# A change to a kernel

A Trainium2 kernel in Tile for eight cores. Each change is traced through the code before it is run; then its result is given, and at the end why.

## The inputs

From the reference program:

~~~python
D_MODEL = 1024
BATCH = 1
SEQ = 512
DEPTH = 2
N_MIXERS = 2
N_A = (DEPTH + 1) // 2
N_B = DEPTH // 2
HG_HEAD_DIM = 128
HG_HEADS = D_MODEL // HG_HEAD_DIM
HG_DIM = HG_HEADS * HG_HEAD_DIM
HG_CHUNK = 64
D_INNER = 2 * D_MODEL
SSM_HEAD_DIM = 64
SSM_HEADS = D_INNER // SSM_HEAD_DIM
SSM_GROUPS = 8
SSM_HPG = SSM_HEADS // SSM_GROUPS
SSM_STATE = 128
SSM_CONV = 5
SSD_CHUNK = 128
GN = SSM_GROUPS * SSM_STATE
CONV_DIM = D_INNER + 2 * GN
B_PROJ = 2 * D_INNER + 2 * GN + 2 * SSM_HEADS
D_FF = ((8 * D_MODEL // 3 + 255) // 256) * 256
FFN_CONV = 3
EPS = 1e-6
kernel_name = "hgrn2_mamba2_convglu_bidir_hybrid"
_first_inputs = setup_float32
_narrow_inputs = setup_float32
~~~

The reference program's inputs, by name, type and shape, before any split over the cores:

~~~text
x: bfloat16 [1, 512, 1024]
norm1_w: bfloat16 [2, 1024]
norm2_w: bfloat16 [2, 1024]
a_w_in: bfloat16 [1, 1024, 5120]
a_lb_logits: bfloat16 [3, 1024]
a_norm_w: bfloat16 [1, 128]
a_w_out: bfloat16 [1, 1024, 1024]
b_w_in: bfloat16 [1, 1024, 6208]
b_conv_w: bfloat16 [1, 5, 4096]
b_conv_b: bfloat16 [1, 4096]
b_dt_bias: bfloat16 [1, 2, 32]
b_a_log: bfloat16 [1, 2, 32]
b_d_skip: bfloat16 [1, 32]
b_norm_w: bfloat16 [1, 2048]
b_w_out: bfloat16 [1, 2048, 1024]
ffn_w_in: bfloat16 [2, 1024, 5632]
ffn_conv_w: bfloat16 [2, 3, 2816]
ffn_conv_b: bfloat16 [2, 2816]
ffn_w_out: bfloat16 [2, 2816, 1024]
final_norm_w: bfloat16 [1024]
~~~

## The kernel

This version passes the check below. Parts that the changes do not touch are left out, as marked.

~~~python
import numpy as np
import ml_dtypes
from concourse import mybir
import concourse.bass as bass
BF = mybir.dt.bfloat16
F32 = mybir.dt.float32
U16 = mybir.dt.uint16
ACT = mybir.ActivationFunctionType
ALU = mybir.AluOpType
G8 = [list(range(8))]
EIGHT = ("core_a", "core_b", "hbm")
EPS = 1e-6
T = 512
TL = 64
KD = 8
def input_shard_spec():
    return {
        "x": (None, EIGHT, None),
        "ffn_conv_w": (None, None, EIGHT),
        "ffn_conv_b": (None, EIGHT),
        "b_norm_w": (None, EIGHT),
    }
def _const_mats():
    p = np.arange(128)[:, None]
    t = np.arange(128)[None, :]
    mats = []
    for d in range(2):
        for h in (64, 32, 16):
            o = t // (2 * h) * (2 * h)
            second = (t - o) >= h
            if d == 0:
                m = np.where(second, (p >= o + h) & (p <= t), (p > t) & (p <= o + h - 1))
            else:
                m = np.where(second, (p >= o + h) & (p < t), (p >= t) & (p <= o + h - 1))
            mats.append(m.astype(np.float32))
        o = t // 16 * 16
        if d == 0:
            b = ((p >= o) & (p <= t)).astype(np.float32) - ((p >= o) & (p <= o + 7))
        else:
            b = ((p >= t) & (p <= o + 15)).astype(np.float32) - ((p >= o + 8) & (p <= o + 15))
        mats += [b, -b]
        if d == 0:
            mats += [(p <= t).astype(np.float32), (p > t).astype(np.float32)]
        else:
            mats += [(p >= t).astype(np.float32), (p < t).astype(np.float32)]
    mats.append((p == t).astype(np.float32))
    c = np.stack(mats, axis=1).astype(ml_dtypes.bfloat16)
    same = (p // 16) == (t // 16)
    mk = np.stack([same & (p <= t), same & (p >= t)], axis=1).astype(np.uint16)
    return np.ascontiguousarray(c), np.ascontiguousarray(mk)
def kernel(tc, ins, outs):
    nc = tc.nc
    V, S, PE, GP, SY = nc.vector, nc.scalar, nc.tensor, nc.gpsimd, nc.sync
    cm, mk = _const_mats()
    cm_d = nc.inline_tensor(cm, name="constmats")
    mk_d = nc.inline_tensor(mk, name="masks16")
    SYNC = mybir.DependencyInfo(mybir.DependencyClass.Sync, mybir.DependencyReason.DATA)
    ENG = mybir.EngineType
    def gate(dma, inst):
        if inst is not None:
            tc.add_manual_dep(dma.ins, inst.ins.name, SYNC, reason="dma window")
        return dma
    def table(name):
        S.preload_act_table_set(name)
    LNEXP, EXPTANH, SILU = "natural_log_exp_and_others", "exp_and_others", "silu_and_others"
    with tc.sbuf_pool(name="sb", bufs=1) as sb, tc.sbuf_pool(name="wk", bufs=2) as wk, \
         tc.psum_pool(name="ps", bufs=8) as ps, \
         tc.manual_schedule(engines={ENG.PE, ENG.Activation, ENG.DVE, ENG.Pool, ENG.SP}):
        def bank(dtype=F32, cols=512, parts=128):
            return ps.tile([parts, cols], dtype, name="bank", tag="bank")
        def rot(shape, dtype, tag):
            small = shape[-1] < 256 and len(shape) == 2
            t = ("sm", 3) if small else (("tf", 7) if dtype == F32 else ("tb", 6))
            return wk.tile(shape, dtype, name=tag, tag=t[0], bufs=t[1])
        xs = sb.tile([64, 1024], BF, name="xs", tag="xs")
        SY.dma_start(out=xs[:], in_=ins["x"][0])
        table(LNEXP)
        pid = SY.partition_id()
        st0 = sb.tile([16, 128], BF, name="st0")
        st1 = sb.tile([32, 128], BF, name="st1")
        st2 = sb.tile([8, 352], BF, name="st2")
        st3 = sb.tile([6, 512], BF, name="st3")
        cmat = sb.tile([128, 15, 128], BF, name="cmat")
        masks = sb.tile([128, 2, 128], U16, name="masks")
        S.dma_start(out=cmat[:, 14], in_=cm_d[:, 14])
        S.dma_start(out=st0[:], in_=ins["norm1_w"].rearrange("l (k p) -> (l k) p", p=128))
        wAo = sb.tile([128, KD, 1024], BF, name="wAo", tag="tBo")
        ident = cmat[:, 14]
        wA = sb.tile([128, KD, 5, 128], BF, name="wA", tag="t12")
        def load_wA(s, after, k0=0, k1=8):
            gate(SY.dma_start(out=wA[:, k0:k1, s], in_=ins["a_w_in"][0, k0 * 128:k1 * 128, bass.ds(pid * 128 + s * 1024, 128)].rearrange("(k p) n -> p k n", p=128)), after)
        load_wA(1, None)
        load_wA(2, None, 0, 6)
        SY.dma_start(out=st1[26:29], in_=ins["a_lb_logits"][:, bass.ds(pid * 128, 128)])
        SY.dma_start(out=st1[0:16], in_=ins["norm2_w"].rearrange("l (k p) -> (l k) p", p=128))
        SY.dma_start(out=st1[16:24], in_=ins["final_norm_w"].rearrange("(k p) -> k p", p=128))
        SY.dma_start(out=st1[24:26], in_=ins["b_norm_w"].rearrange("o (k p) -> (o k) p", p=128))
        SY.dma_start(out=st1[29:30], in_=ins["a_norm_w"][:, :])
        ones = sb.tile([128, 128], BF, name="ones")
        V.memset(ones[:], 1.0)
        zeros = sb.tile([128, 128], BF, name="zeros")
        V.memset(zeros[:], 0.0)
        epsc = sb.tile([128, 1], F32, name="epsc")
        V.memset(epsc[:], EPS)
        cols = sb.tile([128, 64], F32, name="cols")
        hT = sb.tile([128, KD, TL], F32, name="hT")
        uT = sb.tile([128, KD, T], BF, name="uT")
        rsA = sb.tile([128, 8, TL], F32, name="rsA")
        ush = sb.tile([128, KD, TL], BF, name="ush")
        sq = sb.tile([128, KD, TL], BF, name="sq")
        V.memset(sq[:], 0.0)
        wz = sq[:].rearrange("p k t -> p (k t)")
        uTr = uT[:].rearrange("p k (r t) -> p k r t", r=8)
        rsF = rsA[:].rearrange("p r t -> p (r t)")
        def fill(n):
            p = bank()
            for _ in range(n):
                PE.matmul(p[:], lhsT=ones[:], rhs=cmat[:, 0:4].rearrange("p a b -> p (a b)"), start=True, stop=True)
        def make_hw(eng, wofs, a, b):
            eng.tensor_tensor(hw[:, a:b], hT[:, a:b], cols[:, wofs + a:wofs + b].unsqueeze(2).to_broadcast([128, b - a, TL]), ALU.mult)
        def weighted(p, k, i, wofs):
            V.scalar_tensor_tensor(out=ush[:, k], in0=p[:, i * TL:(i + 1) * TL], scalar=cols[:, wofs + k:wofs + k + 1], in1=hw[:, k], op0=ALU.mult, op1=ALU.add)
        def send_h(wofs, piece, pre):
            with tc.collective(replica_groups=G8, shared_outs=[uT[:], rsA[:]], sems=5) as cc:
                ssp = bank()
                def stat(q):
                    for k in (2 * q, 2 * q + 1):
                        PE.matmul(ssp[:, :TL], lhsT=ones[:], rhs=sq[:, k], start=(k == 0), stop=(k == KD - 1))
                for q in range(4):
                    sl = slice(2 * q, 2 * q + 2)
                    p = piece(q)
                    if wofs != 24:
                        for i in range(2):
                            weighted(p, 2 * q + i, i, wofs)
                    src = resid(p, q)
                    if wofs == 24:
                        V.tensor_tensor(ush[:, sl], src, cols[:, wofs + 2 * q:wofs + 2 * q + 2].unsqueeze(2).to_broadcast([128, 2, TL]), ALU.mult)
                    lastsq = S.activation(sq[:, sl], src, ACT.Square)
                    inc = 0
                    for k in (2 * q, 2 * q + 1):
                        inc += cc.remote_dma_broadcast_einops(uTr[:, k], ush[:, k], remote_sem=cc.sems[q], repeat="R p t -> S p R t")
                    cc.wait_inc(cc.sems[q], inc, acquire=[uT[:, sl]])
                    if q > 1:
                        stat(q - 2)
                pre()
                stat(2)
                stat(3)
                lnv = rot([128, TL], F32, "lnv")
                S.activation(lnv[:], ssp[:, :TL], ACT.Ln, scale=1.0 / 1024, bias=epsc[:])
                rstd = rot([128, TL], F32, "rstd")
                last = S.activation(rstd[:], lnv[:], ACT.Exp, scale=-0.5)
                inc = cc.remote_dma_broadcast_einops(rsA[:], rstd[:], remote_sem=cc.sems[4], repeat="R p t -> S p R t")
                cc.wait_inc(cc.sems[4], inc, acquire=[rsA[:]])
            return last, lastsq
        def rs_tok(pool):
            r = pool.tile([128, 2, 4], F32, name="rsT")
            dg = rot([128, T], F32, "dg")
            dgv = dg[:].rearrange("p (z t) -> p z t", z=4)
            V.tensor_tensor(dgv, rsF.rearrange("p (z t) -> p z t", z=4), ident.unsqueeze(1).to_broadcast([128, 4, 128]), ALU.mult)
            V.tensor_reduce(out=r[:, 0], in_=dgv, axis=mybir.AxisListType.X, op=ALU.add)
            V.tensor_scalar(out=r[:, 1], in0=r[:, 0], scalar1=0.5, scalar2=None, op0=ALU.mult)
            return r
        def in_proj(p, w, ks, n=128):
            for k in ks:
                mm = PE.matmul(p[0:n], lhsT=w(k), rhs=uT[:, k], start=(k == 0), stop=(k == KD - 1))
            return mm
        def out_mm(p, lhs_of, rhs_list, d, mid=None):
            n = len(rhs_list)
            d_ = d % (p.shape[-1] // TL)
            o = p[:, d_ * TL:(d_ + 1) * TL]
            for i, (np_, r) in enumerate(rhs_list):
                if mid and i == n - 8:
                    mid()
                mm = PE.matmul(o, lhsT=lhs_of(i, np_, d), rhs=r, start=(i == 0), stop=(i == n - 1))
            return mm
        def resid(p, q):
            sl = slice(2 * q, 2 * q + 2)
            V.tensor_tensor(hT[:, sl], p[:, 0:128].rearrange("p (k t) -> p k t", k=2), hT[:, sl], ALU.add)
            return hT[:, sl]
        def resid_part(p, q0):
            h = hT[:, q0:q0 + 4].rearrange("p k t -> p (k t)")
            return V.tensor_tensor(h, p[:, 0:256], h, ALU.add)
        wFo = sb.tile([128, 8, 3, 1024], BF, name="wFo")
        wF = {}
        def load_wF(l, after, between=lambda: None):
            wF[l] = sb.tile([128, KD, 704], BF, name="wF%d" % l, tag="wF")
            for s in range(2):
                for hh in range(2):
                    gate(SY.dma_start(out=wF[l][:, hh * 4:hh * 4 + 4, s * 352:(s + 1) * 352],
                                      in_=ins["ffn_w_in"][l, hh * 512:(hh + 1) * 512, bass.ds(pid * 352 + s * 2816, 352)].rearrange("(k p) n -> p k n", p=128)), after)
                    between()
        def load_wAo(after, between):
            for a, b in ((0, 2), (2, 4), (4, 6), (6, 8)):
                gate(SY.dma_start(out=wAo[:, a:b], in_=ins["a_w_out"][0, a * 128:b * 128].rearrange("(k p) n -> p k n", p=128)), after)
                between()
        def load_wFo(l, j, after, hhs=range(4)):
            n = 128 if j < 2 else 96
            src = ins["ffn_w_out"][l].rearrange("(r c) n -> c r n", r=8)[j * 128:j * 128 + n]
            for hh in hhs:
                gate(SY.dma_start(out=wFo[0:n, 2 * hh:2 * hh + 2, j], in_=src[:, 2 * hh:2 * hh + 2]), after)
        def load_wFo1(l, j, r, after):
            src = ins["ffn_w_out"][l].rearrange("(r c) n -> c r n", r=8)[j * 128:j * 128 + 128]
            gate(SY.dma_start(out=wFo[:, r, j], in_=src[:, r]), after)
        def load_wFo2(l, half, after, rs_=(0, 4)):
            src = ins["ffn_w_out"][l].rearrange("(r c) n -> c r n", r=8)[256:352]
            cs = slice(512 * half, 512 * half + 512)
            for r in rs_:
                gate(SY.dma_start(out=wFo[0:96, r:r + 4, 2, cs], in_=src[:, r:r + 4, cs]), after)
        wl = {}
        def load_wB(part, after, k0=0, k1=8):
            if part == 0:
                wl["B"] = sb.tile([128, KD, 768], BF, name="wB", tag="t12")
            wB = wl["B"]
            bw = ins["b_w_in"][0]
            for (dst, n, off, mul, a) in ((512, 128, 4096, 128, 0), (640, 128, 5120, 128, 1), (256, 256, 2048, 256, 2), (0, 256, 0, 256, 2)):
                if a == part:
                    gate(SY.dma_start(out=wB[:, k0:k1, dst:dst + n], in_=bw[k0 * 128:k1 * 128, bass.ds(pid * mul + off, n)].rearrange("(k p) n -> p k n", p=128)), after)
        def load_wBo(after):
            wBo = wl["Bo"] = sb.tile([128, 8, 2, 1024], BF, name="wBo", tag="tBo")
            src = ins["b_w_out"][0].rearrange("(r j p) n -> p r j n", r=8, j=2)
            for r in range(8):
                gate(SY.dma_start(out=wBo[:, r], in_=src[:, r]), after)
        warm = bank()
        for _ in range(7):
            PE.matmul(warm[:], lhsT=zeros[:], rhs=wz, start=True, stop=True)
        cp = tc.sbuf_pool(name="la", bufs=1, reuse_waits="tile")
        cur = cp.__enter__()
        xsn = cur.tile([64, 2, 1024], BF, name="xsn", tag="t80")
        xsq, xn = xsn[:, 0], xsn[:, 1]
        x1 = sb.tile([64, 4], F32, name="x1")
        S.activation(xsq[:, 0:512], xs[:, 0:512], ACT.Square, scale=1.0 / 32, accum_out=x1[:, 1:2])
        V.tensor_tensor_reduce(out=xsq[:, 512:1024], in0=xs[:, 512:1024], in1=xs[:, 512:1024], scale=1.0 / 1024, scalar=EPS, op0=ALU.mult, op1=ALU.add, accum_out=x1[:, 2:3])
        S.activation(x1[:, 3:4], x1[:, 1:2], ACT.Ln, bias=x1[:, 2:3])
        S.activation(x1[:, 0:1], x1[:, 3:4], ACT.Exp, scale=-0.5)
        colp = bank(BF, 64)
        PE.transpose(colp[:, 0:16], st0[:], ident[0:16, 0:16])
        PE.matmul(warm[:, 0:360], lhsT=zeros[:], rhs=wz[:, 0:360], start=True, stop=True)
        KL, ABT = [], []
        for d in range(2):
            kl = cur.tile([128, 3, T], BF, name="Kl%d" % d, tag="s4%d" % d)
            GP.memset(kl[:, 2], 0.0)
            ab = cur.tile([128, 4, 128], BF, name="attB%d" % d)
            GP.memset(ab[:], 0.0)
            KL.append(kl)
            ABT.append(ab)
        with tc.collective(replica_groups=G8, shared_outs=[uT[:]], sems=4) as cc:
            def norm_x(a, b):
                V.tensor_scalar(out=xn[:, a:b], in0=xs[:, a:b], scalar1=x1[:, 0:1], scalar2=None, op0=ALU.mult)
            norm_x(0, 256)
            V.tensor_copy(cols[:, 0:16], colp[:, 0:16])
            norm_x(256, 512)
            for q in range(4):
                sl = slice(2 * q, 2 * q + 2)
                if q == 1:
                    norm_x(512, 1024)
                xp = bank(BF, 128)
                for k in range(2):
                    PE.transpose(xp[:, k * TL:(k + 1) * TL], xn[:, (2 * q + k) * 128:(2 * q + k + 1) * 128], ident[0:64, 0:64])
                V.tensor_tensor(ush[:, sl], xp[:].rearrange("p (k t) -> p k t", k=2), cols[:, 2 * q:2 * q + 2].unsqueeze(2).to_broadcast([128, 2, TL]), ALU.mult)
                inc = 0
                for k in (2 * q, 2 * q + 1):
                    inc += cc.remote_dma_broadcast_einops(uTr[:, k], ush[:, k], remote_sem=cc.sems[q], repeat="R p t -> S p R t")
                cc.wait_inc(cc.sems[q], inc, acquire=[uT[:, sl]])
        xp = bank(BF, 512)
        for k in range(KD):
            PE.transpose(xp[:, k * TL:(k + 1) * TL], xs[:, k * 128:(k + 1) * 128], ident[0:64, 0:64])
        for _ in range(3):
            PE.matmul(warm[:], lhsT=zeros[:], rhs=wz, start=True, stop=True)
        hw = sb.tile([128, KD, TL], F32, name="hw", tag="xs")
        for a, b in ((0, 3), (3, 6), (6, 8)):
            g0 = S.copy(hT[:, a:b].rearrange("p k t -> p (k t)"), xp[:, a * TL:b * TL])
        bcb = sb.tile([1, 512], BF, name="bcb")
        dtb = sb.tile([128, 8], BF, name="dtb")
        alog = sb.tile([128, 8], BF, name="alog")
        dsk = sb.tile([128, 4], BF, name="dsk")
        cv = ((0, 256, 0, 256), (256, 384, 2048, 128), (384, 512, 3072, 128))
        small = [lambda: SY.dma_start(out=st2[0:6], in_=ins["ffn_conv_w"].rearrange("l k c -> (l k) c")),
                 lambda: SY.dma_start(out=st2[6:8], in_=ins["ffn_conv_b"][:, :])]
        for (a, b, off, mul) in cv:
            small.append(lambda a=a, b=b, off=off, mul=mul: SY.dma_start(out=st3[0:5, a:b], in_=ins["b_conv_w"][0, :, bass.ds(pid * mul + off, b - a)]))
        for (a, b, off, mul) in cv:
            small.append(lambda a=a, b=b, off=off, mul=mul: SY.dma_start(out=bcb[:, a:b], in_=ins["b_conv_b"][:, bass.ds(pid * mul + off, b - a)]))
        for (a, b, off, mul) in cv:
            small.append(lambda a=a, b=b, off=off, mul=mul: SY.dma_start(out=st3[5:6, a:b], in_=ins["b_conv_b"][:, bass.ds(pid * mul + off, b - a)]))
        wdt = sb.tile([128, KD, 8], BF, name="wdt")
        for i in range(2):
            small.append(lambda i=i: SY.dma_start(out=wdt[:, :, 4 * i:4 * i + 4], in_=ins["b_w_in"][0, :, bass.ds(pid * 4 + 6144 + 32 * i, 4)].rearrange("(k p) n -> p k n", p=128)))
        small.append(lambda: SY.dma_start(out=dsk[:], in_=ins["b_d_skip"][0, bass.ds(pid * 4, 4)].partition_broadcast(128)))
        for d in range(2):
            small.append(lambda d=d: SY.dma_start(out=dtb[:, d * 4:d * 4 + 4], in_=ins["b_dt_bias"][0, d, bass.ds(pid * 4, 4)].partition_broadcast(128)))
            small.append(lambda d=d: SY.dma_start(out=alog[:, d * 4:d * 4 + 4], in_=ins["b_a_log"][0, d, bass.ds(pid * 4, 4)].partition_broadcast(128)))
        small.reverse()
        def some(n):
            for _ in range(n):
                if small:
                    small.pop()()
        load_wA(2, g0, 6, 8)
        load_wA(0, g0)
        some(1)
        SY.dma_start(out=cmat[:, 0:7], in_=cm_d[:, 0:7])
        load_wA(3, g0)
        some(2)
        load_wA(4, g0)
        some(1)
        SY.dma_start(out=cmat[:, 7:14], in_=cm_d[:, 7:14])
        SY.dma_start(out=masks[:], in_=mk_d[:])
        load_wAo(None, lambda: some(2))
        load_wF(0, None, lambda: some(2))
        load_wFo(0, 0, None, range(3))
        vtok = cur.tile([128, 4, 128], BF, name="vtok")
        ogn = cur.tile([128, 8, TL], BF, name="ogn")
        oall = cur.tile([128, 8, TL], BF, name="oall")
        lfT, kk, E, pf, lfs, ee = [], [], [], [], [], []
        w_a = lambda s: (lambda k: wA[:, k, s])
        def expneg(p, cap=float(2.0 ** 60)):
            e = rot([128, T], F32, "ge")
            S.activation(e[:], p[:], ACT.Exp, scale=-1.0)
            V.tensor_scalar(out=e[:], in0=e[:], scalar1=cap, scalar2=None, op0=ALU.min)
            return e
        def sigmoid_of(e):
            l = rot([128, T], F32, "gl")
            S.activation(l[:], e[:], ACT.Ln, bias=1.0)
            sg = rot([128, T], F32, "sg")
            S.activation(sg[:], l[:], ACT.Exp, scale=-1.0)
            return sg
        gb = []
        def f2(d):
            a = rot([128, T], F32, "gla")
            S.activation(a[:], ee[d][:], ACT.Ln, scale=lb, bias=1.0)
            b = rot([128, T], F32, "glb")
            S.activation(b[:], ee[d][:], ACT.Ln, bias=1.0)
            gb.append(b)
            lf = rot([128, T], BF, "glf")
            V.tensor_tensor(lf[:], a[:], b[:], ALU.subtract)
            lfs.append(lf)
        def f3(d):
            tp = bank(BF)
            for I in range(4):
                PE.transpose(tp[:, I * 128:(I + 1) * 128], lfs[d][:, I * 128:(I + 1) * 128], ident)
            lt = cur.tile([128, 4, 128], BF, name="lfT%d" % d)
            V.tensor_copy(lt[:].rearrange("p a b -> p (a b)"), tp[:])
            lfT.append(lt)
        def k_of(d):
            tk = rot([128, T], F32, "tk")
            S.activation(tk[:], gb[d][:], ACT.Exp, scale=-1.0)
            kt = cur.tile([128, T], BF, name="kk%d" % d)
            V.tensor_scalar(out=kt[:], in0=tk[:], scalar1=lbr[:, 3:4], scalar2=lbr[:, 2:3], op0=ALU.mult, op1=ALU.add)
            kk.append(kt)
        def decay(d, m):
            if len(E) == d:
                E.append(cur.tile([128, 7, T], BF, name="E%d" % d, tag="t8%d" % d))
            c0 = bank()
            for I in range(4):
                PE.matmul(c0[:, I * 128:(I + 1) * 128], lhsT=lfT[d][:, I], rhs=cmat[:, 7 * d + m], start=True, stop=True)
            S.activation(E[d][:, m], c0[:], ACT.Exp)
        MORD = (6, 5, 0, 1, 2, 4, 3)
        hs = (64, 32, 16)
        Ql = [cur.tile([128, 3, T], BF, name="Ql%d" % d, tag="s3%d" % d) for d in range(2)]
        Kl = KL
        Qb, Kb, Qf, Kf, Kx = ([cur.tile([128, 3 if n == "Kx" else 4, 128], BF, name="%s%d" % (n, d)) for d in range(2)] for n in ("Qb", "Kb", "Qf", "Kf", "Kx"))
        def scaled(d, m):
            ev = E[d][:, m]
            fl = lambda t: t[:].rearrange("p a b -> p (a b)")
            if m == 6:
                V.tensor_tensor(fl(Kf[d]), kk[d][:], ev, ALU.mult)
            elif m == 5:
                V.tensor_tensor(fl(Qf[d]), qT[:], ev, ALU.mult)
                td = 127 if d == 0 else 0
                Dt = cur.tile([128, 4], F32, name="Dt%d" % d)
                V.tensor_copy(Dt[:], ev.rearrange("p (i t) -> p i t", i=4)[:, :, td])
                kf, kx = Kf[d], Kx[d]
                if d == 0:
                    seq = ((0, kf[:, 0], 1), (2, kf[:, 1], 2), (1, kx[:, 0], 2))
                else:
                    seq = ((0, kf[:, 3], 2), (2, kf[:, 2], 1), (1, kx[:, 0], 1))
                for (o, src, di) in seq:
                    V.tensor_scalar(out=kx[:, o], in0=src, scalar1=Dt[:, di:di + 1], scalar2=None, op0=ALU.mult)
            elif m < 3:
                h = hs[m]
                v5 = lambda ap: ap.rearrange("p (i b x h) -> p i b x h", i=4, x=2, h=h)
                x_q, x_k = (1, 0) if d == 0 else (0, 1)
                V.tensor_tensor(v5(Ql[d][:, m])[:, :, :, x_q], v5(qT[:])[:, :, :, x_q], v5(ev)[:, :, :, x_q], ALU.mult)
                V.tensor_tensor(v5(Kl[d][:, m])[:, :, :, x_k], v5(kk[d][:])[:, :, :, x_k], v5(ev)[:, :, :, x_k], ALU.mult)
            elif m == 4:
                (V if d else GP).tensor_tensor(fl(Kb[d]), kk[d][:], ev, ALU.mult)
            else:
                GP.tensor_tensor(fl(Qb[d]), qT[:], ev, ALU.mult)
        attA = cur.tile([128, 4, T], BF, name="attA", tag="attA")
        pa = []
        def att_off(d):
            for J in range(4):
                if d == 0:
                    pa.append(bank())
                    PE.matmul(pa[J][:, J * 128:(J + 1) * 128], lhsT=zeros[:], rhs=ones[:], start=True, stop=True)
                p = pa[J]
                for I in range(4):
                    if I == J or (I > J) != (d == 0):
                        continue
                    if abs(I - J) == 1:
                        kq = Kf[d][:, J]
                    elif (I, J) in ((2, 0), (1, 3)):
                        kq = Kx[d][:, 0]
                    elif (I, J) in ((3, 0), (0, 3)):
                        kq = Kx[d][:, 1]
                    else:
                        kq = Kx[d][:, 2]
                    PE.matmul(p[:, I * 128:(I + 1) * 128], lhsT=kq, rhs=Qf[d][:, I], start=True, stop=True)
        def att_lev(d, li, J):
            p = pa[J]
            h = hs[li]
            for b in range(64 // h):
                o = b * 2 * h
                c = J * 128 + o
                if d == 0:
                    PE.matmul(p[o:o + h, c + h:c + 2 * h], lhsT=Kl[0][:, li, c:c + h], rhs=Ql[0][:, li, c + h:c + 2 * h], start=True, stop=True)
                elif h > 16:
                    PE.matmul(p[o + h:o + 2 * h, c:c + h], lhsT=Kl[1][:, li, c + h:c + 2 * h], rhs=Ql[1][:, li, c:c + h], start=True, stop=True)
                else:
                    PE.matmul(p[o:o + 2 * h, c:c + h], lhsT=Kl[1][:, li, c:c + 2 * h], rhs=Ql[1][:, li, c:c + h], start=True, stop=True)
        def att_bot(d):
            pb = bank()
            for I in range(4):
                PE.matmul(pb[:, I * 128:(I + 1) * 128], lhsT=Kb[d][:, I], rhs=Qb[d][:, I], start=True, stop=True)
            return pb
        def att_pred(d, pb):
            V.copy_predicated(ABT[d][:], masks[:, d].unsqueeze(1).to_broadcast([128, 4, 128]), pb[:].rearrange("p (a b) -> p a b", a=4))
        with tc.collective(replica_groups=G8, shared_outs=[oall[:]], sems=1) as cc:
            lbr = cur.tile([128, 4], F32, name="lbr")
            lb = lbr[:, 1:2]
            def lower_bound():
# ... lines 431 to 433 left out
                lbm = cur.tile([128, 4], F32, name="lbm")
# ... lines 435 to 437 left out
                lbe = cur.tile([128, 4], F32, name="lbe")
# ... lines 439 to 455 left out
            def vproj(i):
                for k in range(KD):
                    PE.matmul(pv[:, i * 128:(i + 1) * 128], lhsT=uT[:, k, i * 128:(i + 1) * 128], rhs=wA[:, k, 3], start=(k == 0), stop=(k == KD - 1))
# ... lines 459 to 475 left out
            qT = cur.tile([128, T], BF, name="qT")
# ... lines 477 to 508 left out
            H = [slice(0, 256), slice(256, 512)]
            for hh in range(2):
                for J in range(4):
                    if J % 2 == 0:
                        S.copy(attA[:, J, H[hh]], pa[J][:, H[hh]])
                    else:
                        V.tensor_copy(attA[:, J, H[hh]], pa[J][:, H[hh]])
                if hh == 0:
# ... lines 517 to 520 left out
            gsn = cur.tile([128, T], BF, name="gsn")
# ... lines 522 to 552 left out
            ccol = sb.tile([128, 48], F32, name="ccol")
# ... lines 554 to 556 left out
            cbh = sb.tile([128, 4], F32, name="cbh")
            V.tensor_scalar(out=cbh[:], in0=cps[:, 24:48].rearrange("p (j t) -> p j t", t=6)[:, :, 5], scalar1=0.5, scalar2=None, op0=ALU.mult)
            bcbh = sb.tile([1, 512], BF, name="bcbh")
            V.tensor_scalar(out=bcbh[:], in0=bcb[:], scalar1=0.5, scalar2=None, op0=ALU.mult)
            dskf = sb.tile([128, 4], F32, name="dskf")
            mid_og = V.tensor_copy(dskf[:], dsk[:])
            make_hw(V, 16, 0, 8)
            diag = sb.tile([128, 4, 5, 128], BF, name="diag")
            dI = sb.tile([128, 4, 128], BF, name="dI")
        def mk_diag(j):
            for t5 in range(5):
                GP.tensor_scalar(out=diag[:, j, t5], in0=ident, scalar1=ccol[:, 24 + j * 6 + t5:25 + j * 6 + t5], scalar2=0.5, op0=ALU.mult, op1=ALU.mult)
        def mk_dI():
            for hh in range(4):
                GP.tensor_scalar(out=dI[:, hh], in0=ident, scalar1=dskf[:, hh:hh + 1], scalar2=None, op0=ALU.mult)
# ... lines 572 to 574 left out
        def pieceA(q):
            pO = bank(F32, 128)
            for d in (2 * q, 2 * q + 1):
                out_mm(pO, lambda i, n, d: wAo[:, i, d * 128:(d + 1) * 128], [(128, oall[:, r]) for r in range(8)], d)
            return pO
        pgs = []
        def ffn_run(l):
            def run(k0, k1):
                if not k0:
                    pgs[:] = [bank() for _ in range(3)]
                for k in range(k0, k1):
                    in_proj(pgs[0], lambda k: wF[l][:, k, 0:128], (k,), 128)
                    if k < KD - 2:
                        in_proj(pgs[1], lambda k: wF[l][:, k, 128:256], (k,), 128)
            return run
# ... lines 590 to 592 left out
        def ffn(l, npre, gg, hooks):
# ... lines 594 to 597 left out
            hact = fp_.tile([128, 3, T], BF, name="hact")
            hall = fp_.tile([128, 3, 8, TL], BF, name="hall")
# ... lines 600 to 604 left out
            def gate_x(j, n):
                if j == 0:
                    ffn_run(l)(npre, KD)
                else:
                    in_proj(pgs[j], w_g(j, n), range((0, 6, 0)[j], KD), n)
                gx = fp_.tile([128, T], F32, name="gx", bufs=3)
                V.tensor_tensor(gx[0:n], pgs[j][0:n], rsF[0:n], ALU.mult)
                cv = fp_.tile([128, T], F32, name="cv", bufs=3)
                S.activation(cv[0:n], gx[0:n], ACT.Identity, scale=ccol[0:n, j * 8 + l * 3 + 1:j * 8 + l * 3 + 2], bias=ccol[0:n, j * 8 + 6 + l:j * 8 + 7 + l])
                gxs.append(gx)
                cvs.append(cv)
            def gate_c(j, n):
                gx, cv = gxs[j], cvs[j]
                cw = ccol[0:n, j * 8 + l * 3:j * 8 + l * 3 + 3]
                V.scalar_tensor_tensor(out=cv[0:n, 1:T], in0=gx[0:n, 0:T - 1], scalar=cw[:, 0:1], in1=cv[0:n, 1:T], op0=ALU.mult, op1=ALU.add)
                V.scalar_tensor_tensor(out=cv[0:n, 0:T - 1], in0=gx[0:n, 1:T], scalar=cw[:, 2:3], in1=cv[0:n, 0:T - 1], op0=ALU.mult, op1=ALU.add)
                ga = fp_.tile([128, T], F32, name="ga", bufs=3)
                S.activation(ga[0:n], cv[0:n], ACT.Silu)
                gr = fp_.tile([128, T], BF, name="gr", bufs=3)
                gates.append((ga, gr))
            def gate_r(j, n):
                ga, gr = gates[j]
                (GP if j < 2 else V).tensor_tensor(gr[0:n], ga[0:n], rsF[0:n], ALU.mult)
            gate_x(0, 128)
            gate_x(1, 128)
# ... lines 630 to 658 left out
            def piece(q, mid=None):
                return piece_d((2 * q, 2 * q + 1), mid)
            def piece_d(ds, mid=None):
                n = len(ds)
                p2 = bank(F32, TL * n)
                for i, d in enumerate(ds):
                    if i and mid:
                        mid()
                    if d < 4:
                        out_mm(p2, lw2, r2, d)
                    elif n == 1:
                        out_mm(p2, lw, r01 + r2, d, mid)
                    else:
                        out_mm(p2, lw, r01 + r2, d)
                return p2
            piece.ds = piece_d
            return piece, fpool
        piece, fpool = ffn(0, 2, gF, (lambda g: (make_hw(GP, 8, 4, 8), mk_diag(2), mk_diag(3), load_wFo1(0, 1, 0, gQ), load_wFo1(0, 1, 1, g), load_wFo(0, 1, g, range(1, 4)), load_wFo2(0, 0, g)), lambda g: load_wFo2(0, 1, g, (0,)), lambda g: (load_wFo2(0, 1, g, (4,)), load_wB(0, g)), lambda g: load_wB(1, g, 0, 5)))
        wB = wl["B"]
        w_b = lambda j: (lambda k: wB[:, k, 256 + j * 128:256 + (j + 1) * 128])
        pBC = []
        def bc_run(a, b):
            if not a:
                pBC[:] = [bank(), bank()]
            for k in range(a, b):
                for p, j, kq in ((pBC[0], 2, k), (pBC[1], 3, k - 4)):
                    if 0 <= kq < KD:
                        PE.matmul(p[:], lhsT=w_b(j)(kq), rhs=uT[:, kq], start=(kq == 0), stop=(kq == KD - 1))
# ... lines 687 to 700 left out
        xraw = cur.tile([128, 4, T + 4], BF, name="xraw")
        V.memset(xraw[:, :, 0:2], 0.0)
        V.memset(xraw[:, :, T + 2:T + 4], 0.0)
        def raw(j, p):
            return V.tensor_tensor(xraw[:, j, 2:T + 2], p[:], rsF, ALU.mult)
        rsT = None
        L = cur.tile([128, 8, T], BF, name="Lm")
        yall = cur.tile([128, 2, 8, TL], BF, name="yall")
        xtok = cur.tile([128, 4, 256], BF, name="xtok")
        x4 = xtok[:].rearrange("p z (h c) -> p z h c", h=4)
        xd = cur.tile([128, 2, 4, 256], BF, name="xd")
        zg = cur.tile([128, 4, 256], BF, name="zg")
        Rm = cur.tile([128, 8, 4, 128], BF, name="Rm", tag="rm")
        Hin = cur.tile([128, 2, 4, 256], BF, name="Hin")
        Ufw, Sfw, Ubw, Sbw = cmat[:, 5], cmat[:, 6], cmat[:, 12], cmat[:, 13]
        def xconv(hz):
            pxt = bank()
            for zz in range(2):
                z = hz * 2 + zz
                for j in range(2):
                    o = pxt[:, zz * 256 + j * 128:zz * 256 + (j + 1) * 128]
                    for t5 in range(5):
                        PE.matmul(o, lhsT=xraw[:, j, z * 128 + t5:z * 128 + t5 + 128], rhs=diag[:, j, t5], start=(t5 == 0), stop=False)
                    PE.matmul(o, lhsT=ones[0:1, :], rhs=bcbh[:, j * 128:(j + 1) * 128], start=False, stop=True)
            thx = rot([128, T], F32, "th")
            S.activation(thx[:], pxt[:], ACT.Tanh)
            V.scalar_tensor_tensor(out=xtok[:, hz * 2:hz * 2 + 2].rearrange("p a b -> p (a b)"), in0=thx[:], scalar=1.0, in1=pxt[:], op0=ALU.add, op1=ALU.mult)
        def xdt(*zz):
            for z in zz:
                for d in range(2):
                    GP.tensor_tensor(xd[:, d, z].rearrange("p (h c) -> p h c", h=4), x4[:, z],
                                     dt[:, z, 4 * d:4 * d + 4].unsqueeze(2).to_broadcast([128, 4, 64]), ALU.mult)
        def bconv(j):
            pcv = bank()
            for t5 in range(5):
                PE.matmul(pcv[:], lhsT=diag[:, j, t5], rhs=xraw[:, j, t5:t5 + T], start=(t5 == 0), stop=(t5 == 4))
            vb = rot([128, T], F32, "vb")
            th2 = rot([128, T], F32, "th")
            S.activation(th2[:], pcv[:], ACT.Tanh, bias=cbh[:, j:j + 1])
            S.activation(vb[:], pcv[:], ACT.Identity, bias=cbh[:, j:j + 1])
            res = cur.tile([128, T], BF, name="bc%d" % j)
            V.scalar_tensor_tensor(out=res[:], in0=th2[:], scalar=1.0, in1=vb[:], op0=ALU.add, op1=ALU.mult)
            return res
        def lmat(h):
            pl = bank()
            PE.matmul(pl[:], lhsT=Sfw, rhs=Rm[:, h].rearrange("p a b -> p (a b)"), start=True, stop=False)
            PE.matmul(pl[:], lhsT=Sbw, rhs=Rm[:, 4 + h].rearrange("p a b -> p (a b)"), start=False, stop=True)
            S.activation(L[:, h], pl[:], ACT.Exp)
        with tc.collective(replica_groups=G8, shared_outs=[yall[:]], sems=2) as cc:
            dtx = cur.tile([128, 4, 8], F32, name="dtx")
            thz = cur.tile([128, 4, 256], BF, name="thz")
            aB = cur.tile([128, 8], F32, name="aB")
# ... lines 753 to 766 left out
            dta = cur.tile([128, 4, 8], F32, name="dta")
# ... lines 768 to 771 left out
            dt = cur.tile([128, 4, 8], F32, name="dt")
            V.scalar_tensor_tensor(out=dt[:], in0=dtx[:], scalar=0.0, in1=dta[:], op0=ALU.max, op1=ALU.add)
            laf = cur.tile([128, 4, 8], F32, name="laf")
            V.scalar_tensor_tensor(out=laf[:], in0=dt[:], scalar=-1.0, in1=aB[:].unsqueeze(1).to_broadcast([128, 4, 8]), op0=ALU.mult, op1=ALU.mult)
            lab = cur.tile([128, 4, 8], BF, name="lab")
            V.tensor_copy(lab[:], laf[:])
            def rmat(hd):
                m = Ufw if hd < 4 else Ubw
                S.activation(Rm[:, hd, 2], m, ACT.Copy, scale=laf[:, 2, hd:hd + 1])
                for z in (0, 1):
                    V.tensor_scalar(out=Rm[:, hd, z], in0=m, scalar1=laf[:, z, hd:hd + 1], scalar2=None, op0=ALU.mult)
            for hd in (0, 4, 1, 5, 2, 6, 3, 7):
                GP.tensor_scalar(out=Rm[:, hd, 3], in0=(Ufw if hd < 4 else Ubw), scalar1=laf[:, 3, hd:hd + 1], scalar2=None, op0=ALU.mult)
            def zgate(z):
                pz = bank(F32, 256)
                for k in range(KD):
                    PE.matmul(pz[:], lhsT=uT[:, k, z * 128:(z + 1) * 128], rhs=wB[:, k, 0:256], start=(k == 0), stop=(k == KD - 1))
                S.activation(thz[:, z], pz[:], ACT.Tanh, scale=rsT[:, 1, z:z + 1])
                V.scalar_tensor_tensor(out=zg[:, z], in0=thz[:, z], scalar=1.0, in1=pz[:], op0=ALU.add, op1=ALU.mult)
# ... lines 791 to 793 left out
            BT = bconv(2)
# ... lines 795 to 800 left out
            dec = cur.tile([128, 5, 4, 8], F32, name="dec")
# ... lines 802 to 808 left out
            sA = cur.tile([128, 2, 4, 4], F32, name="sA")
            sB = cur.tile([128, 2, 3, 4], F32, name="sB")
# ... lines 811 to 813 left out
            for d in range(2):
                hd = slice(4 * d, 4 * d + 4)
                a, t = ((0, 1) if d == 0 else (2, 1))
                V.tensor_tensor(sB[:, d, 0:2], sA[:, d, a:a + 2], dec[:, 2, t:t + 2, hd], ALU.mult)
            V.tensor_tensor(sB[:, 0, 2], sB[:, 0, 0], dec[:, 2, 2, 0:4], ALU.mult)
            V.tensor_tensor(sB[:, 1, 2], sB[:, 1, 1], dec[:, 2, 1, 4:8], ALU.mult)
            xs1 = cur.tile([128, 2, 6, 256], BF, name="xs1")
# ... lines 821 to 829 left out
            CT = bconv(3)
# ... lines 831 to 838 left out
            Btok = cur.tile([128, 4, 128], BF, name="Btok")
# ... lines 840 to 845 left out
            CB = rot([128, T], BF, "CB")
            S.copy(CB[:], pcb[:])
            CBm = cur.tile([128, 2, T], BF, name="CBm")
            for d, m in enumerate((Ufw, Ubw)):
                V.tensor_tensor(CBm[:, d].rearrange("p (a b) -> p a b", a=4), CB[:].rearrange("p (a b) -> p a b", a=4), m.unsqueeze(1).to_broadcast([128, 4, 128]), ALU.mult)
            def lm(z):
                zs = slice(z * 128, (z + 1) * 128)
                for d in range(2):
                    (GP if z > 2 else V).tensor_tensor(L[:, 4 - 4 * d:8 - 4 * d, zs], L[:, 0:4, zs], CBm[:, d, zs].unsqueeze(1).to_broadcast([128, 4, 128]), ALU.mult)
            srcs = {(0, 1): ((0, 0),), (0, 2): ((1, 1), (0, 3)), (1, 1): ((2, 1), (3, 4)), (1, 0): ((1, 0), (2, 3), (3, 5)),
                    (1, 2): ((3, 2),), (0, 3): ((2, 2), (1, 4), (0, 5))}
            def states(d, zt):
                lst = srcs[(d, zt)]
                ph = bank(F32, 256)
                for i, (z, e) in enumerate(lst):
                    PE.matmul(ph[:], lhsT=Btok[:, z], rhs=xs1[:, d, e], start=(i == 0), stop=(i == len(lst) - 1))
                S.copy(Hin[:, d, zt], ph[:])
            late = cur.tile([128, 4, 4, 256], BF, name="late", tag="rm")
            off, yz = late[:, 0:2], late[:, 2]
            yT = late[:, 3].rearrange("p a b -> p (a b)").rearrange("p (j t) -> p j t", j=2)
            ssy = cur.tile([128, 4], F32, name="ssy")
            yrs = cur.tile([128, 4], F32, name="yrs")
            drs = cur.tile([128, 4, 128], BF, name="drs")
            pys = {}
            def offs(z):
                zs = slice(z * 128, (z + 1) * 128)
                for d in range(2):
# ... lines 873 to 876 left out
                    if z == 3:
                        for h in range(4):
                            S.activation(off[:, d, z, h * 64:(h + 1) * 64], pf_[:, h * 64:(h + 1) * 64], ACT.Copy, scale=dec[:, 3 + d, z, 4 * d + h:4 * d + h + 1])
                    else:
                        V.tensor_tensor(off[:, d, z].rearrange("p (h c) -> p h c", h=4), pf_[:].rearrange("p (h c) -> p h c", h=4),
                                        dec[:, 3 + d, z, 4 * d:4 * d + 4].unsqueeze(2).to_broadcast([128, 4, 64]), ALU.mult)
            def ymm(z):
                zs = slice(z * 128, (z + 1) * 128)
                py = bank(F32, 256)
                ops = []
                for h in range(4):
                    cs = slice(h * 64, (h + 1) * 64)
                    ops += [(py[:, cs], dI[:, h], xtok[:, z, cs]), (py[:, cs], L[:, 4 + h, zs], xd[:, 0, z, cs]), (py[:, cs], L[:, h, zs], xd[:, 1, z, cs])]
                ops += [(py[:], ident, off[:, d, z]) for d in range(2) if (d, z) in srcs]
                for i, (o, a, b) in enumerate(ops):
                    PE.matmul(o, lhsT=a, rhs=b, start=(i == 0), stop=(i == len(ops) - 1))
                pys[z] = py
            def yout(z):
                V.scalar_tensor_tensor(out=yz[:, z], in0=pys[z][:], scalar=rsT[:, 1, z:z + 1], in1=zg[:, z], op0=ALU.mult, op1=ALU.mult)
                scr = rot([128, 256], BF, "scr")
                if z == 3:
                    V.tensor_tensor_reduce(out=scr[:], in0=yz[:, z], in1=yz[:, z], scale=1.0, scalar=0.0, op0=ALU.mult, op1=ALU.add, accum_out=ssy[:, z:z + 1])
                else:
                    S.activation(scr[:], yz[:, z], ACT.Square, accum_out=ssy[:, z:z + 1])
            def ynorm():
                S.activation(yrs[:], ssy[:], ACT.Ln, scale=1.0 / 256, bias=epsc[:])
                S.activation(yrs[:], yrs[:], ACT.Exp, scale=-0.5)
                for z in range(4):
                    V.tensor_scalar(out=drs[:, z], in0=ident, scalar1=yrs[:, z:z + 1], scalar2=None, op0=ALU.mult)
            def ytr(a):
                pts = [bank(F32, 256), bank(F32, 256)]
                for j in range(2):
                    for z in (a, a + 1):
                        PE.matmul(pts[j][:, (z - a) * 128:(z - a + 1) * 128], lhsT=yz[:, z, j * 128:(j + 1) * 128], rhs=drs[:, z], start=True, stop=True)
                return pts
            def yev(a, pts):
                ts = slice(a * 128, a * 128 + 256)
                V.tensor_scalar(out=yT[:, 0, ts], in0=pts[0][:], scalar1=cols[:, 40:41], scalar2=None, op0=ALU.mult)
                S.activation(yT[:, 1, ts], pts[1][:], ACT.Copy, scale=cols[:, 41:42])
# ... lines 916 to 954 left out
        def pieceB(q):
            pM = bank(F32, 128)
            for d in (2 * q, 2 * q + 1):
                out_mm(pM, lambda i, n, d: wBo[:, i % 8, i // 8, d * 128:(d + 1) * 128], rB, d)
            return pM
# ... lines 960 to 963 left out
        every = sb.tile([128, 4, 1024], BF, name="every", tag="tBo")
        rsE = sb.tile([128, 4, 1], F32, name="rsE")
        fs = sb.tile([64, 1], F32, name="fs")
        fl_ = sb.tile([64, 1], F32, name="fl")
        split4 = lambda ap: ap.rearrange_multi_partition("(p a) f -> p a f", a=4)
        ROWS = "R p a f -> S (R p) a f"
        pieces = ((0, 1), (2, 3), (4, 5), (6,), (7,))
        with tc.collective(replica_groups=G8, shared_outs=[every[:], rsE[:]], sems=6) as cc:
            ssp = bank()
            def fin_a(q, mid=None):
                ds = pieces[q]
                sl = slice(ds[0], ds[-1] + 1)
                p = piece.ds(ds, mid)
                src = hT[:, sl]
                if len(ds) == 1:
                    weighted(p, ds[0], 0, 32)
                V.tensor_tensor(src, p[:].rearrange("p (k t) -> p k t", k=len(ds)), src, ALU.add)
                if len(ds) > 1:
                    V.tensor_tensor(ush[:, sl], src, cols[:, 32 + ds[0]:33 + ds[-1]].unsqueeze(2).to_broadcast([128, len(ds), TL]), ALU.mult)
                S.activation(sq[:, sl], src, ACT.Square)
            def fin_b(q):
                ds = pieces[q]
                fp = bank(BF, 128 * len(ds), 64)
                for i, k in enumerate(ds):
                    PE.transpose(fp[:, i * 128:(i + 1) * 128], ush[:, k], ident)
                for k in ds:
                    PE.matmul(ssp[0:64, 0:1], lhsT=sq[:, k], rhs=ones[:, 0:1], start=(k == 0), stop=(k == KD - 1))
                cs = slice(ds[0] * 128, (ds[-1] + 1) * 128)
                ftq = ftoks[q]
                V.tensor_copy(ftq[:], fp[:])
                inc = cc.remote_dma_broadcast_einops(every[:, :, cs], split4(ftq[:]), remote_sem=cc.sems[q], repeat=ROWS)
                cc.wait_inc(cc.sems[q], inc, acquire=[every[:, :, cs]])
# ... lines 996 to 1008 left out
        fin = sb.tile([128, 4, 1024], BF, name="fin", tag="t12")
        orows = outs[0][0].rearrange("(p a) f -> p a f", a=4)
        def scaled_out(eng, a, c0=0, c1=1024):
            o, i = fin[:, a, c0:c1], every[:, a, c0:c1]
            if eng is S:
                S.activation(o, i, ACT.Copy, scale=rsE[:, a])
            else:
                V.tensor_scalar(out=o, in0=i, scalar1=rsE[:, a], scalar2=None, op0=ALU.mult)
            return lambda q: q.dma_start(out=orows[:, a, c0:c1], in_=o)
# ... lines 1018 to 1027 left out
~~~

## The check

Each version is built for the chip and then run in the instruction-level simulator with its race detector on. The run must end, and the outputs must be finite and agree with the reference within bounds. A version can fail by a data race, a semaphore race, a deadlock, NaN or inf, wrong values, a read of memory that it has not written, or a refusal by the build. The simulator fills memory that was never written with NaN and refuses most reads of bytes that still belong to an earlier tile. Tile gives a tile its slot at its first write; tiles of one tag take their slots in the order in which the code first writes them, while other ready work may be reordered; a deadlock over slots is found when the kernel is built. The race detector takes semaphore waits and drains, with what follows from them, as order. Queue order serves between TensorE's matmuls and transposes, except in the row-tile case below; on another engine it does not order a compute instruction's write after an earlier compute instruction's read, whatever the distance. It also counts as data races, when nothing orders them, two engines on one PSUM bank and 32-partition quadrant, reads included; two matmuls from different row tiles of one tiling mode into one bank and quadrant; and two Pool instructions in which different Q7 cores both read or both write the same 16 partitions, the cores being counted from each operand's start partition. A wait on an engine's compute instruction covers its earlier compute instructions. Most reads of SBUF or PSUM bytes last written under another tensor's name are refused, padding included.

## Change 1, to the kernel above

~~~diff
--- before.py
+++ after.py
@@ -213,8 +213,9 @@
             wB = wl["B"]
             bw = ins["b_w_in"][0]
             for (dst, n, off, mul, a) in ((512, 128, 4096, 128, 0), (640, 128, 5120, 128, 1), (256, 256, 2048, 256, 2), (0, 256, 0, 256, 2)):
-                if a == part:
-                    gate(SY.dma_start(out=wB[:, k0:k1, dst:dst + n], in_=bw[k0 * 128:k1 * 128, bass.ds(pid * mul + off, n)].rearrange("(k p) n -> p k n", p=128)), after)
+                ks = ((k0, k1),) if a != 2 or dst == 0 else ((0, 4), (4, 8))
+                for ka, kb in ks if a == part else ():
+                    gate(SY.dma_start(out=wB[:, ka:kb, dst:dst + n], in_=bw[ka * 128:kb * 128, bass.ds(pid * mul + off, n)].rearrange("(k p) n -> p k n", p=128)), after)
         def load_wBo(after):
             wBo = wl["Bo"] = sb.tile([128, 8, 2, 1024], BF, name="wBo", tag="tBo")
             src = ins["b_w_out"][0].rearrange("(r j p) n -> p r j n", r=8, j=2)
~~~

### Trace

1. Diff, one hunk, inside `load_wB`. The removed pair is `if a == part:` with a single gated DMA over `wB[:, k0:k1, dst:dst + n]`. The new lines form `ks`, a tuple of k ranges, and loop `for ka, kb in ks if a == part else ():`, issuing one gated SP DMA per range. Buffers touched: `wB` ([128, 8, 768] bf16, tag "t12") and DRAM `b_w_in`. No PSUM bank, pool tag, collective semaphore or tile shape is edited.

2. Does the new `for` line parse as meant? The iterable is the conditional expression `ks if a == part else ()`. For a non-matching entry it is the empty tuple, so nothing is issued, which is what the removed `if` did. `ks` is computed before the test, but only from `a`, `dst`, `k0` and `k1`, all bound by the entry and the arguments.

3. Run part 0, from the printed hook `load_wB(0, g)`: k0=0, k1=8. Entry (512, 128, 4096, 128, 0) has a=0, so `a != 2` holds and `ks` is ((0, 8),). One DMA writes `wB[:, 0:8, 512:640]` from rows 0:1024. The other three entries give (). This is identical to the former behaviour, and the first write that gives `wB` its slot stays in place.

4. Run part 1, from `load_wB(1, g, 0, 5)`: entry (640, 128, 5120, 128, 1) gives ((0, 5),), so one DMA writes `wB[:, 0:5, 640:768]` from rows 0:640. The caller's range is still honoured; whichever unseen call supplies k 5 to 8 goes through the same branch, unaltered.

5. Run part 2. Entry (256, 256, 2048, 256, 2) has a=2 and dst=256, so `ks` is ((0, 4), (4, 8)). The first trip writes `wB[:, 0:4, 256:512]` from `bw[0:512, ...]`; the second writes `wB[:, 4:8, 256:512]` from `bw[512:1024, ...]`. Entry (0, 256, 0, 256, 2) has dst=0 and gives ((k0, k1),), one DMA into columns 0:256. Does the split leave a hole? Together the ranges name k 0..7 and columns 256..511 exactly once per call, with the column offset `pid * 256 + 2048` in both. No byte is missed.

6. Shapes: `bw[ka * 128:kb * 128, ...]` has 512 rows, and `"(k p) n -> p k n", p=128` yields [128, 4, 256]. The destination slice is [128, 4, 256]. Row 512 + p of the second half lands at k=4 on partition p, which matches the unsplit layout (4 * 128 = 512). Both sides are bf16, so there is no cast, which the Trainium skill's DMA page confines to GpSimd; issuing from SP is legal.

7. The fixed (0, 4), (4, 8) ignores k0 and k1. Could that lose or corrupt data? The part 2 call is in lines left out, so its arguments are unknown. With the defaults 0 and 8 the coverage equals the old one. With narrower arguments the new code would write a superset, with the same weight values, and never fewer bytes than before. A repeated write would be an ordinary tile write, whose WAW and WAR dependencies Tile tracks. Neither case changes a value.

8. Ordering of the extra DMA. The DMA page says that two DMAs on one queue are not ordered with each other and that only the full completion count shows the data landed. Do the halves need mutual order? They write disjoint k rows, so no. The reader is `lhsT=wB[:, k, 256 + j * 128:...]` through `w_b`. A matmul with k=0..3 depends on the first half, k=4..7 on the second; Tile records each access by tile region and emits the semaphore waits. No hand-written count covers these DMAs; `cc.wait_inc` concerns only broadcasts.

9. Gate and hang. `gate(..., after)` adds a Sync edge from the same earlier instruction to each half. Each half is queued on SP right where the single DMA was, so its gate makes the second wait for nothing that the first did not. No backward edge appears, and no tile is introduced, so slots on "t12" keep their order: `wA`, `wB`, then `fin`. `fin` must now follow both halves and their readers, which precede it in program order.

10. Descriptor load: a half has 128 partitions by 4 runs of 512 bytes. At 16 engines that is about 32 data descriptors each, far under the 65,535 limit. SBUF use is unchanged.

11. Weighing: no fault was found. The riskiest new access is the second half, `wB[:, 4:8, 256:512]`, read by the k=4..7 matmuls; `wB[:, ka:kb, dst:dst + n]` with (4, 8) writes exactly those bytes under the name `wB`, and Tile's tracking supplies the wait. The unseen call arguments leave only a small doubt. The forecast is that the version passes.

Verdict before the run: it passes the check (chance of passing: 96 in 100).

### Result

The version passed the check.

## Why change 1 passed

A near version read memory that it had not written, or went out of bounds:

~~~text
concourse.bass_interp.WorkerFailure: Worker process crashed during simulation: 1 (exit code 1), 2 (exit code 1), 3 (exit code 1), 4 (exit code 1), 5 (exit code 1), 6 (exit code 1), 7 (exit code 1), 8 (exit code 1)
Worker 1 raised RuntimeError: Attempt to read data for sbuf tensor wB_944 (id: 109) accessed memory that's potentially conflicting with
- wA_119 (line 89, id: 14)
(The other workers' errors are in this exception's `raised`, and on stderr.)
~~~

From that version to this one:

~~~diff
--- before.py
+++ after.py
@@ -215,6 +215,6 @@
             for (dst, n, off, mul, a) in ((512, 128, 4096, 128, 0), (640, 128, 5120, 128, 1), (256, 256, 2048, 256, 2), (0, 256, 0, 256, 2)):
                 ks = ((k0, k1),) if a != 2 or dst == 0 else ((0, 4), (4, 8))
-                for k0, k1 in ks if a == part else ():
-                    gate(SY.dma_start(out=wB[:, k0:k1, dst:dst + n], in_=bw[k0 * 128:k1 * 128, bass.ds(pid * mul + off, n)].rearrange("(k p) n -> p k n", p=128)), after)
+                for ka, kb in ks if a == part else ():
+                    gate(SY.dma_start(out=wB[:, ka:kb, dst:dst + n], in_=bw[ka * 128:kb * 128, bass.ds(pid * mul + off, n)].rearrange("(k p) n -> p k n", p=128)), after)
         def load_wBo(after):
             wBo = wl["Bo"] = sb.tile([128, 8, 2, 1024], BF, name="wBo", tag="tBo")
~~~

The risk was the new inner loop disturbing the k range that later entries use. The tuple of entries is walked with a=2 twice: first `(256, 256, 2048, 256, 2)`, then `(0, 256, 0, 256, 2)`, whose range is `((k0, k1),)`.

In the passing version `for ka, kb in ks if a == part else ():` leaves `k0` and `k1` alone. With the defaults 0 and 8 the dst=256 entry writes k 0..3 and 4..7, and the dst=0 entry still writes `wB[:, 0:8, 0:256]`.

The near version reused the arguments: `for k0, k1 in ks ...`. After the dst=256 entry they hold 4 and 8, so the dst=0 entry loads only k 4..7. `wB[:, 0:4, 0:256]` is never written under that name. `zgate` reads `rhs=wB[:, k, 0:256]` for every k in `range(KD)`. Those bytes last belonged to `wA`, which shares tag "t12", and the message names just that pair: `wB_944` against `wA_119`. The message names no instruction, so `zgate` as the reader is likely. The deciding rule, that most reads of bytes last written under another tensor's name are refused, comes from the checker's description and the message.

On a chip. No chip run of this version is shown, and a pass in the simulator leaves that open.

The trace in hindsight. Steps 5 and 7 decided it: the dst=0 entry takes `((k0, k1),)` and coverage is complete. Step 5 did not say that fresh names `ka, kb` keep k0 and k1 intact for the next entry, the one point where the near version broke.

Step 7, "narrower arguments the new code would write a superset, with the same weight values, and never fewer bytes than before", holds only inside 0..8, which KD=8 ensures. Steps 4 and 7 rest on calls left out; the pass settles that the full range was loaded before its reads. Step 10's 32 data descriptors per engine recounts: 128 × 4 / 16 = 32.

To carry over. When a loop is added inside a loop over table entries, check whether its targets rebind a name that a later entry still reads, and compare the ranges written with the ranges read.
